# A change to a kernel

A Trainium2 kernel in Tile. Each change is traced through the code before it is run; then its result is given, and at the end why.

## The inputs

From the reference program:

~~~python
D_MODEL = 1024
BATCH = 1
SEQ = 256
DEPTH = 2
N_A_LAYERS = DEPTH // 2
N_B_LAYERS = DEPTH - N_A_LAYERS
M_HEADS = 4
M_DV = D_MODEL // M_HEADS
M_DK = M_DV // 2
M_CHUNK = 64
GATE_CAP = 15.0
M_QK_W = M_HEADS * M_DK
M_V_W = M_HEADS * M_DV
M_IN_COLS = 2 * M_QK_W + 2 * M_V_W + 2 * M_HEADS
M_SPLITS = [M_QK_W, 2 * M_QK_W, 2 * M_QK_W + M_V_W, 2 * M_QK_W + 2 * M_V_W, 2 * M_QK_W + 2 * M_V_W + M_HEADS]
A_HEAD_DIM = 64
A_Q_HEADS = D_MODEL // A_HEAD_DIM
A_KV_HEADS = 4
A_GROUP = A_Q_HEADS // A_KV_HEADS
WINDOW = 128
ROPE_DIM = A_HEAD_DIM // 4
ROPE_THETA = 500000.0
D_FF = 4 * D_MODEL
PLE_DIM = 256
LN_EPS = 1e-5
DEEPNORM_ALPHA = (2 * DEPTH) ** 0.25
DEEPNORM_BETA = (8 * DEPTH) ** -0.25
DEPTH_2 = 1
HEAD_DIM = 64
N_HEADS_NSA = 8
N_KV_NSA = 2
GROUP_NSA = N_HEADS_NSA // N_KV_NSA
N_HEADS_FOX = 8
MIX_WIDTH = (N_HEADS_NSA + N_HEADS_FOX) * HEAD_DIM
NSA_Q_W = N_HEADS_NSA * HEAD_DIM
NSA_KV_W = N_KV_NSA * HEAD_DIM
FOX_W = N_HEADS_FOX * HEAD_DIM
D_PLE = 256
def setup_inputs(seed=0):
    out = dict(first_inputs(seed))
    for name, value in second_inputs(seed + 1).items():
        if name != "x":
            out[name + "_2"] = value
    return out
def setup_inputs(seed=0):
    import zlib
    import numpy as np
    out = dict(_drawn_inputs(seed))
    spreads = {}
    factors = {'a_b_igate': 58.458,
     'a_head_norm_g': 8.0,
     'kv_b': 4.555,
     'b_b_q': 8.0,
     'b_sinks': 8.0,
     'ple_b_gate': 8.0,
     'ffn1_norm_2': 2.808,
     'q_norm_nsa_2': 4.938,
     'k_norm_cmp_2': 30.547,
     'k_norm_slc_2': 8.0,
     'k_norm_win_2': 8.0,
     'cmp_pos_k_2': 8.0,
     'cmp_pos_v_2': 25.809,
     'q_norm_fox_2': 4.44,
     'k_norm_fox_2': 3.766,
     'ffn2_norm_2': 4.224,
     'ple_gate_norm_2': 28.662,
     'ple_norm_2': 12.147,
     'out_norm_nsa_2': 3.624,
     'out_norm_fox_2': 3.8}
    for name, (base, spread) in spreads.items():
        noise = np.random.default_rng([zlib.crc32(name.encode()), seed]).standard_normal(out[name].shape)
        drawn = base * np.exp(spread * noise) if base else spread * noise
        out[name] = jnp.asarray(drawn.astype(out[name].dtype))
    for name, factor in factors.items():
        out[name] = (out[name] * factor).astype(out[name].dtype)
    return out
~~~

## The kernel

This version passes the check below. Parts that the changes do not touch are left out, as marked.

~~~python
import heapq
import math
from contextlib import ExitStack, contextmanager
from itertools import chain
import numpy as np
import concourse.bass as bass
import concourse.tile as tile
from concourse import mybir
from concourse._compat import with_exitstack
F32 = mybir.dt.float32
F32R = mybir.dt.float32r
BF16 = mybir.dt.bfloat16
# ... lines 13 to 16 left out
PSUM = bass.MemoryType.PSUM
SBUF = bass.MemoryType.SB
P = 128
D = 1024
S = 256
# ... lines 22 to 25 left out
RMS_EPS = 1e-6
ALPHA = (2 * 2) ** 0.25
DK = 128
TAIL = 3
C_ID, C_PRV, C_CAU, C_MT = 0, 128, 256, 384
C_INV = 512
C_CS2 = 528
C_CMN = 592
C_CM1 = 624
C_REP = 656
C_BLK = 784
C_SEL = 792
C_PAIR = 794
C_GRP = 798
C_W = 800
def _tables():
    t = np.zeros((P, C_W), np.float32)
    r = np.arange(P)
    t[:, C_ID:C_ID + P] = np.eye(P)
    t[:, C_CAU:C_CAU + P] = np.where(r[None, :] <= r[:, None], 0.0, NEG)
    t[:, C_PRV:C_PRV + P] = np.where(r[None, :] > r[:, None], 0.0, NEG)
    t[:, C_MT:C_MT + P] = np.where(r[:, None] <= r[None, :], 0.0, -NEG)
    half = np.arange(8, dtype=np.float32)
    inv1 = np.power(np.float32(500000.0), -half * np.float32(2.0 / 16)).astype(np.float32)
    t[:, C_INV:C_INV + 16] = np.tile(inv1, 2)[None, :]
    inv2 = np.power(np.float32(500000.0), -np.arange(0, 16, 2, dtype=np.float32) / np.float32(16)).astype(np.float32)
    for k in range(NT):
        pos = (k * P + r).astype(np.float32)
        ang = pos[:, None] * inv2[None, :]
        t[:, C_CS2 + 16 * k:C_CS2 + 16 * k + 16] = np.tile(np.cos(ang), 2)
        t[:, C_CS2 + 32 + 16 * k:C_CS2 + 48 + 16 * k] = np.tile(np.sin(ang), 2)
        ok = (16 * np.arange(16)[None, :] + 31 <= (k * P + r)[:, None]) & (np.arange(16)[None, :] < 15)
        t[:, C_CMN + 16 * k:C_CMN + 16 * k + 16] = np.where(ok, 0.0, NEG)
        t[:, C_CM1 + 16 * k:C_CM1 + 16 * k + 16] = ok
    gn, hn = np.arange(32), np.arange(P)
    t[:32, C_REP:C_REP + P] = (gn[:, None] % 16 == hn[None, :] % 16) & (gn[:, None] // 16 == hn[None, :] // 64)
    t[:, C_BLK:C_BLK + 8] = (r[:, None] // 16) == np.arange(8)[None, :]
    row = (r % 64)[:, None]
    t[:, C_SEL:C_SEL + 2] = (row < 8) & (row % 2 == np.arange(2)[None, :])
    t[:, C_PAIR:C_PAIR + 4] = (row < 8) & (row // 2 == np.arange(4)[None, :])
    t[:, C_GRP:C_GRP + 2] = (r[:, None] // 16) == np.arange(2)[None, :]
    return t
class _Engine:
    def __init__(self, sched, key, eng):
        self._s, self._key, self._eng = sched, key, eng
    def __getattr__(self, method):
        return lambda *a, **k: self._s.record(self._key, self._eng, method, a, k)
class _Op:
    __slots__ = ("eng", "call", "cost", "seq", "prio", "need", "users", "ready", "tiles", "table", "end", "dma", "alts", "cols")
# ... lines 75 to 80 stand in the diff
    WINDOW = 900
    STEAL = 1500.0
    TICK = 10240 / 3
    SWITCH = 1500.0
    def __init__(self, tc):
        self.tc, nc = tc, tc.nc
        self.ops, self.off = [], 0.0
        self.tensor = _Engine(self, "PE", nc.tensor)
        self.vector = _Engine(self, "DVE", nc.vector)
        self.scalar = _Engine(self, "ACT", nc.scalar)
        self.gpsimd = _Engine(self, "POOL", nc.gpsimd)
        self.sync = _Engine(self, "SP", nc.sync)
        self.tag_of, self.bufs, self.reserve = {}, {}, {}
        self.order = {}
        self.hist = {}
        self.masks = {}
        self.held = None
    def tile(self, pool, shape, dtype, tag, name, bufs, reserve=None):
        t = pool.tile(shape, dtype, tag=tag, name=name, bufs=bufs)
        ap = t[tuple(slice(None) for _ in shape)]
        self.tag_of[ap.name] = tag
        self.bufs[tag], self.reserve[tag] = bufs, reserve
        return ap
    @contextmanager
    def glue(self, cost=None):
        self.held = []
        yield
        calls, self.held = self.held, None
        self.add("PE", calls, cost)
    def parts(self, ap):
        if ap.space == PSUM:
            return (0,)
        pat = ap.ap
        key = (pat, ap.offset)
        if key not in self.masks:
            off = np.array([ap.offset % pat[0][0]])
            for st, n in pat[1:]:
                off = (off[:, None] + st * np.arange(n)[None, :]).reshape(-1)
            self.masks[key] = tuple(np.unique(off // self.GRAIN).tolist())
        return self.masks[key]
    def record(self, eng, obj, method, args, kw):
        if self.held is not None and eng == "PE":
            self.held.append((obj, method, args, kw))
            return None
        return self.add(eng, [(obj, method, args, kw)])
    def add(self, eng, calls, cost=None):
        op = _Op()
        op.eng, op.call, op.seq = eng, calls, len(self.ops)
        op.prio = op.seq
        preds, tiles, read, wrote = set(), [], {}, {}
        for _, _, args, kw in calls:
            out = kw.get("out", args[0] if args else None)
            accum = kw.get("accum_out")
            for a in list(args) + list(kw.values()):
                if not isinstance(a, bass.AP) or a.space not in (PSUM, SBUF):
                    continue
                w = a is out or a is accum
# ... lines 138 to 140 left out
        for name in tiles:
# ... lines 142 to 145 left out
            for p in rd:
                if p in h and h[p][0] is not None:
                    preds.add(h[p][0])
            for p in wr:
                if p in h:
                    if h[p][0] is not None:
                        preds.add(h[p][0])
                    preds.update(h[p][1])
            for p in rd:
                o, r = h.get(p, (None, ()))
                h[p] = (o, r + (op.seq,))
            for p in wr:
                h[p] = (op.seq, ())
        op.tiles, op.need, op.users, op.ready = tiles, len(preds), [], 0.0
        for p in preds:
            self.ops[p].users.append(op.seq)
        op.table, op.dma, op.cols = None, None, 0.0
        op.cost, op.alts = sum(self.cost(op, c) for c in calls), {}
        if cost is not None:
            op.cost = cost
        self.ops.append(op)
        return op
    def also(self, call, key, method, *args, **kw):
        obj = {"DVE": self.vector, "POOL": self.gpsimd, "ACT": self.scalar}[key]._eng
        alt = _Op()
        alt.eng, alt.dma, alt.table, alt.cols = key, None, None, 0.0
        c = (obj, method, args, kw)
        call.alts[key] = ([c], self.cost(alt, c))
    def cost(self, op, call):
        _, method, args, kw = call
        out = kw.get("out", args[0] if args else None)
        size = lambda a: int(np.prod(a.shape[1:]))
        if op.eng == "PE":
            rhs = args[2] if method == "matmul" else args[1]
            n = size(rhs)
            if method == "transpose":
                op.cols += 2 * n * args[1].shape[0] / 128
                return 2.0 + max(n, 64) * 0.84
            passes = 4.0 if rhs.dtype == F32 or (rhs.dtype == F32R and n < 256) else 1.0
            op.cols += n * passes * rhs.shape[0] / 128
            if rhs.dtype == F32:
                n = max(n, size(args[1]))
            return 2.0 + max(n, 32) * passes / 2.4
        if op.eng == "SP":
            op.dma = float(np.prod(out.shape)) * 4.0
            return 450.0
        n = size(out)
        src = [a for a in list(args) + list(kw.values()) if isinstance(a, bass.AP) and a is not out]
        psum = any(a.space == PSUM for a in src)
        if op.eng == "ACT":
            if method == "activation":
                op.table = ACT_SETS.get(args[2].name)
            extra = sum(isinstance(kw.get(k), bass.AP) for k in ("bias", "scale", "accum_out"))
            return n / 1.2 + (51 if psum else 93) + 93 * extra
        if op.eng == "POOL":
            return 230 + 165.0 * n if kw.get("op") == ALU.pow else 100 + (1.8 if method == "tensor_tensor" else 0.9) * n
        if method in ("tensor_reduce", "bn_stats"):
# ... lines 203 to 210 stand in the diff
        for o in ops:
            o.prio = at
            if o.eng == "PE":
                at += o.cost
            o.prio = at if o.eng != "PE" else at - o.cost
        after = {}
        touch = {}
        for o in ops:
            for t in o.tiles:
                if t in self.tag_of:
                    touch.setdefault(t, []).append(o.seq)
        for tag, seq in self.order.items():
            n = self.bufs[tag]
            for i in range(len(seq) - n):
                f = touch[seq[i + n]][0]
                for s in touch[seq[i]]:
                    if s < f:
                        after.setdefault(s, []).append(f)
        for o in reversed(ops):
            if o.eng != "PE" and o.users:
                o.prio = max(ops[u].prio for u in o.users)
# ... lines 232 to 238 stand in the diff
        left = {}
        for o in ops:
            for t in o.tiles:
                if t in self.tag_of:
                    left[t] = left.get(t, 0) + 1
        free = {tag: [0.0] * n for tag, n in self.bufs.items()}
        nxt = {tag: 0 for tag in self.order}
        held = set()
        at_of, need, ahead = {}, {}, {tag: [] for tag in self.order}
        span = {}
        for o in ops:
            for t in o.tiles:
                if t in self.tag_of:
                    span.setdefault(t, [o.seq, o.seq])[1] = o.seq
        for tag, seq in self.order.items():
            live, need[tag] = [], []
            for i, t in enumerate(seq):
                at_of[t] = i
                live = [x for x in live if x >= span[t][0]] + [span[t][1]]
                need[tag].append(len(live))
            if max(need[tag]) > self.bufs[tag]:
                raise RuntimeError(f"{tag}: {max(need[tag])} slots of {self.bufs[tag]} at {seq[need[tag].index(max(need[tag]))]}")
        def fits(tag, ts):
            ms = [at_of[t] for t in ts]
            if len(free[tag]) < len(ms):
                return False
            later = ahead[tag] + ms
            return all(need[tag][i] + sum(h > i for h in later) <= self.bufs[tag] for i in range(nxt[tag], max(ms)))
        engs = ("PE", "ACT", "DVE", "POOL", "SP")
        at = {e: 0.0 for e in engs}
        avail = {e: [] for e in engs}
        future = {e: [] for e in engs}
        blocked = {}
        dma_at, table, order = 0.0, None, []
        tick = [self.TICK, 2.0, 0.0]
        parked, done, front = [], [False] * len(ops), 0
        def push(o):
            if o.seq > front + self.WINDOW:
                heapq.heappush(parked, (o.seq, o.seq))
            else:
                heapq.heappush(future[o.eng], (o.ready, o.prio, o.seq))
        for o in ops:
            if o.need == 0:
                push(o)
        todo = len(ops)
        while todo:
            best = None
            for e in engs:
# ... lines 287 to 292 left out
                if best is None or s < best[0]:
                    best = (s, e)
            if best is None:
                raise RuntimeError("no order found: " + str({t: [ops[s].call[0][1] for _, s in b][:4] for t, b in blocked.items() if b}))
            now, e = best
            thief = None
            for x in ("POOL", "DVE", "ACT"):
                if at[x] > now or avail[x] or future[x] and future[x][0][0] <= now:
                    continue
                for src in ("DVE", "ACT"):
                    if src == x:
                        continue
                    wait = max(0.0, at[src] - now)
                    for p, s in sorted(avail[src]):
                        o = ops[s]
                        wait += o.cost
                        if x in o.alts and o.alts[x][1] + self.STEAL < wait and not any(t in self.tag_of and t not in held for t in o.tiles if t != o.call[0][2][0].name):
                            thief = (x, src, p, s)
# ... lines 311 to 315 left out
            if thief:
                e, src, p, s = thief
                avail[src].remove((p, s))
                heapq.heapify(avail[src])
                ops[s].eng = e
                ops[s].call, ops[s].cost = ops[s].alts[e]
                ops[s].alts = {}
                heapq.heappush(avail[e], (p, s))
            while future[e] and future[e][0][0] <= now:
                _, p, s = heapq.heappop(future[e])
# ... lines 326 to 331 left out
            else:
                _, s = heapq.heappop(avail[e])
# ... lines 334 to 338 left out
            for tag, ts in fresh.items():
                if not fits(tag, ts):
                    heapq.heappush(blocked.setdefault(tag, []), (o.prio, s))
                    ok = False
                    break
                late = max(late, sorted(free[tag])[len(ts) - 1])
            if not ok:
                continue
            if late > now:
                o.ready = late
                push(o)
                continue
            for t in o.tiles:
                tag = self.tag_of.get(t)
                if tag is None or t in held:
                    continue
                free[tag].remove(min(free[tag]))
                held.add(t)
                ahead[tag].append(at_of[t])
                seq = self.order[tag]
                moved = False
                while nxt[tag] < len(seq) and seq[nxt[tag]] in held:
                    nxt[tag] += 1
                    moved = True
                if moved:
                    for _, b in blocked.pop(tag, []):
                        ops[b].ready = max(ops[b].ready, now)
                        push(ops[b])
            cost = o.cost
            if e == "PE":
                while now >= tick[0]:
                    tick = [tick[0] + self.TICK, 1.0 if tick[2] >= 3060 else 2.0, 0.0]
                cost *= tick[1]
                tick[2] += o.cols
            if e == "ACT" and o.table is not None and o.table != table:
                cost += 1280.0
                table = o.table
            end = now + cost
            at[e] = end
            if o.dma is not None:
                dma_at = max(dma_at, now + 100.0) + o.dma / self.DMA_RATE
                end = dma_at + self.DMA_LAT
            o.end = end
            order.append((now, s))
            todo -= 1
            done[s] = True
            while front < len(ops) and done[front]:
                front += 1
            while parked and parked[0][0] <= front + self.WINDOW:
                v = ops[heapq.heappop(parked)[1]]
                v.ready = max(v.ready, now)
# ... lines 390 to 396 stand in the diff
            for t in o.tiles:
                if t in left:
                    left[t] -= 1
                    if left[t] == 0:
                        tag = self.tag_of[t]
                        free[tag].append(end + self.LAT)
                        ahead[tag].remove(at_of[t])
                        for _, b in blocked.pop(tag, []):
                            ops[b].ready = max(ops[b].ready, now)
                            push(ops[b])
        self.makespan = max(o.end for o in ops); print("predicted", self.makespan)
        self.order_list = order
        with self.tc.manual_schedule():
            for _, s in order:
                for obj, method, args, kw in ops[s].call:
                    getattr(obj, method)(*args, **kw)
class XT:
    def __init__(self, hi, lo):
        self.hi, self.lo = hi, lo
    def st(self, k, t):
        c = slice(t * P, (t + 1) * P)
        return self.hi[:, k, c], self.lo[:, k, c]
    def mv(self, k):
        return self.hi[:, k, :], self.lo[:, k, :]
self_end = object()
class Block:
    def __init__(self, ctx, tc, A, out, dbg):
        self.nc, self.A, self.out, self.dbg = Sched(tc), A, out, dbg or {}
        self.n = 0
        pool = lambda name, **kw: ctx.enter_context(tc.tile_pool(name=name, bufs=1, **kw))
        self.cp, self.wp, self.xp, self.sp = pool("cp"), pool("wp"), pool("xp"), pool("sp")
        self.pp = pool("pp", space=PSUM)
    def nm(self, s):
        self.n += 1
        return f"{s}_{self.n}"
    def const(self, w, name, dtype=F32, p=P):
        return self.cp.tile([p, w], dtype, name=name)[:, :]
    def _t(self, pool, w, tag, dtype, bufs, reserve, p=P):
        return self.nc.tile(pool, [p, w], dtype, tag, self.nm(tag), bufs, reserve)
    def nat(self, dtype=F32, w=1024):
        return self._t(self.xp, 1024, "nat", dtype, 9, 2)[:, :w]
    def hT(self, dtype=F32, w=512):
        return self.h2(dtype, w)
    def h2(self, dtype=F32, w=512):
        return self._t(self.xp, 512, "h2", dtype, 14, 3)[:, :w]
    def ps(self):
        return self._t(self.pp, 512, "ps", F32, 8, 2)
    def sm(self, tag, w, dtype=F32, bufs=2, p=P):
        return self._t(self.sp, w, tag, dtype, bufs, None, p)
# ... lines 446 to 450 left out
    def bcast(self, src, w):
        t = self._t(self.xp, 1024, "bc", F32, 2, None)[:, :w]
        self.nc.sync.dma_start(t, src.partition_broadcast(P))
# ... lines 454 to 457 left out
    def wsplit(self, src, hi, lo):
        nc = self.nc
        nc.also(nc.scalar.copy(hi, src), "DVE", "tensor_copy", hi, src)
        b = hi.bitcast(F32)
        nc.also(nc.vector.tensor_sub(lo, src, b), "POOL", "tensor_tensor", lo, src, b, op=ALU.subtract)
    def wload(self, src, na, nb, gain=None):
        nc = self.nc
        per = max(1, 1024 // nb)
        state = []
        def load():
# ... lines 468 to 470 left out
            for v in src if isinstance(src, list) else [src]:
# ... lines 472 to 475 left out
        def get(a):
# ... lines 477 to 480 left out
            if a0 not in parts:
# ... lines 482 to 486 left out
                if gain is None:
                    self.wsplit(raw[:, a0:a0 + m, :], hi, lo)
                for x in range(m if gain is not None else 0):
                    g = gain[:, a0 + x:a0 + x + 1]
                    nc.scalar.activation(hi[:, x, :], raw[:, a0 + x, :], AF.Identity, scale=g)
# ... lines 492 to 496 left out
    def wcols(self, W, c0, n, nk=NKD, per=None, gain=None):
        v = W.rearrange("(k p) n -> p k n", p=P)
        per = per or min(nk, 2048 // n)
        fs = [self.wload(v[:, k0:k0 + min(per, nk - k0), c0:c0 + n], min(per, nk - k0), n, None if gain is None else gain[:, k0:k0 + per])
# ... lines 501 to 521 left out
    def go(*gens):
        for g in gens:
            for _ in g:
                pass
    @staticmethod
    def weave(*pairs):
        live = [[iter(g), n] for g, n in pairs]
        while live:
            for p in list(live):
                for _ in range(p[1]):
                    if next(p[0], self_end) is self_end:
                        live.remove(p)
                        break
    def lin(self, X, t, wf, n, evac):
        ps = self.ps()[:, :n]
        for k in range(NKD):
            self.mb(ps, X.st(k, t), wf(k), k == 0, k == NKD - 1)
            yield
        evac(ps)
    def split(self, src, hi, lo):
        self.nc.scalar.copy(hi, src)
        self.nc.vector.tensor_sub(lo, src, hi.bitcast(F32))
    def to_T(self, src, X, t, k0, nblk):
        c = slice(t * P, (t + 1) * P)
        for b in range(0, nblk, 4):
            m = min(4, nblk - b)
            ps = self.ps()[:, :m * P].rearrange("p (b t) -> p b t", b=m)
            with self.nc.glue():
                for j in range(m):
                    self.nc.tensor.transpose(ps[:, j, :], src[:, (b + j) * P:(b + j + 1) * P], self.ident)
            self.split(ps, X.hi[:, k0 + b:k0 + b + m, c], X.lo[:, k0 + b:k0 + b + m, c])
    def consts(self):
# ... lines 554 to 556 left out
        self.ident = self.tab[:, :P]
# ... lines 558 to 567 left out
    def rsqrt(self, dst, src, w):
        self.nc.gpsimd.tensor_tensor(dst, src, self.nhalf[:, :w], op=ALU.pow)
    def logsig(self, x, dst, w):
        nc = self.nc
        a, e, u, c = (self.sm("lg" + s, 16, bufs=1)[:, :w] for s in "aeuc")
        nc.vector.scalar_tensor_tensor(a, x, -1.0, x, op0=ALU.mult, op1=ALU.max)
        nc.scalar.activation(e, a, AF.Exp, scale=-1.0)
# ... lines 575 to 580 left out
    def layer_norm(self, y, g, b, dst):
        nc = self.nc
        st = self.sm("lnst", 12)[:, :].rearrange("p (a b) -> p a b", a=2)
        mv, rs = self.sm("lnmv", 2), self.sm("lnrs", 1)
# ... lines 585 to 591 left out
    def rms_norm(self, x, g, dst, w=D):
        nc = self.nc
        ss, rs = self.sm("rmss", 1), self.sm("rmrs", 1)
# ... lines 595 to 598 left out
    def proj_ple(self, l, W, res):
        nc = self.nc
        pn, hi, lo = self.h2(), self.h2(F32R), self.h2(F32R)
# ... lines 602 to 606 left out
        for t in range(NT):
            for g in range(2):
                ps = self.ps()
                self.gemm_b(ps, X, t, wf[g], range(2))
                nc.scalar.copy(res[t][:, g * 512:(g + 1) * 512], ps)
                yield
    def ffn(self, X, ups, dn, F, finish):
# ... lines 614 to 618 left out
        def newpair(i):
            hi, lo = self.hT(F32R), self.hT(F32R)
            hTs[i] = XT(*(a[:, :].rearrange("p (k t) -> p k t", k=2) for a in (hi, lo)))
            return hTs[i]
        def act(pss):
            r, h = self.h2(), self.h2()
# ... lines 625 to 631 left out
        def up_b(g0):
            wfs = [self.wcols(W, g0 * 512, 512) for W in ups]
            prs = [newpair(2 * g0 + j) for j in range(2)]
            def run(t):
                pss = [self.ps() for _ in ups]
# ... lines 637 to 642 left out
        def up_a(i):
# ... lines 644 to 655 left out
            nc.scalar.copy(r(pr.hi), h)
            nc.vector.tensor_sub(r(pr.lo), h, r(pr.hi).bitcast(F32))
        runs = [up_b(g) for g in range(nb // 2)]
# ... lines 659 to 661 left out
        accs = [[self.ps() for _ in range(2)] for _ in range(NT)]
# ... lines 663 to 689 left out
    def lin_tiles(self, X, W, groups, evac):
        for i0 in range(0, len(groups), 2):
            gs = groups[i0:i0 + 2]
            wfs = [self.wcols(W, c0, n) for c0, n in gs]
            for t in range(NT):
                for j, (c0, n) in enumerate(gs):
                    yield from self.lin(X, t, wfs[j], n, lambda ps: evac(t, i0 + j, ps))
# ... lines 697 to 712 left out
    def mlstm(self, X, xs, W, b_ig, b_fg, head_g, w_out, finish):
        nc = self.nc
        qk = []
        def qk_proj(i):
# ... lines 717 to 721 left out
            q = self.hT()
            nc.scalar.copy(q, ps)
# ... lines 724 to 727 left out
        gb = self.sm("gb", 8, bufs=1)
# ... lines 729 to 733 left out
        rg = self.h2()[:8, :S]
        nc.scalar.copy(rg, psg[:8, :S])
        psg = self.ps()
        for t in range(NT):
            nc.tensor.transpose(psg[:, t * 8:(t + 1) * 8], rg[:, t * P:(t + 1) * P], self.ident[:8, :8])
        G = self.sm("mlg", 16, bufs=1)
        nc.vector.tensor_add(G.rearrange("p (t c) -> p t c", t=2), psg[:, :16].rearrange("p (t c) -> p t c", t=2),
                             gb[:, None, :].to_broadcast([P, 2, 8]))
        nc.scalar.activation(G, G, AF.Tanh, scale=1.0 / 15.0)
        nc.vector.tensor_scalar_mul(G, G, 15.0)
        LF = self.sm("mllf", 16, bufs=1)
        self.logsig(G, LF, 16)
        psr = self.ps()
        for t in range(NT):
            nc.tensor.transpose(psr[:4, t * P:(t + 1) * P], G[:, t * 8:t * 8 + 4], self.ident)
            nc.tensor.transpose(psr[:4, S + t * P:S + (t + 1) * P], LF[:, t * 8 + 4:t * 8 + 8], self.ident)
        R = self.h2()[:4, :]
# ... lines 751 to 755 left out
        one = self.ones[:4, :]
# ... lines 757 to 761 left out
        m0 = self.sm("m0", 1, bufs=1)[:4, :]
# ... lines 763 to 767 left out
        for i, r in enumerate((c[:, b0], c[:, b1], cx[:, b0], m[:, b0], m[:, b1])):
            nc.tensor.transpose(psc[:, 4 * i:4 * i + 4], r, self.ident[:4, :4])
        cols = self.sm("mcol", 20, bufs=1)
        nc.vector.tensor_copy(cols[:, :12], psc[:, :12])
        nc.scalar.activation(cols[:, 12:20], psc[:, 12:20], AF.Exp, scale=-1.0)
# ... lines 773 to 775 left out
        def score(h):
            pg = self.ps()[:, :384]
            mmul = nc.tensor.matmul
            mmul(pg[:, 0:S], self.ident[:4, h:h + 1].to_broadcast([4, P]), g, start=True, stop=False, skip_group_check=True)
            mmul(pg[:, S:384], self.ident[:4, h:h + 1].to_broadcast([4, P]), g[:, b1], start=False, stop=False, skip_group_check=True)
            mmul(pg[:, 0:P], self.id16, self.mt16, start=False, stop=False, skip_group_check=True)
            mmul(pg[:, S:384], self.id16, self.mt16, start=False, stop=True, skip_group_check=True)
            dm = self.h2()[:, :384]
            for i, cc in enumerate((0, 8, 4)):
                nc.scalar.activation(dm[:, i * P:(i + 1) * P], pg[:, i * P:(i + 1) * P], AF.Exp, scale=-1.0, bias=cols[:, cc + h:cc + h + 1])
# ... lines 786 to 790 left out
            pm = self.hT()[:, :384]
            nc.vector.scalar_tensor_tensor(pm, pss, DK ** -0.5, dm, op0=ALU.mult, op1=ALU.mult)
            Ps.append(pm)
        def all_scores():
            for h in range(4):
                score(h)
                yield
        vs = [self.nat(), self.nat()]
        v = self.lin_tiles(X, W, [(D, 512), (D + 512, 512)], lambda t, i, ps: nc.scalar.copy(vs[t][:, i * 512:(i + 1) * 512], ps))
# ... lines 800 to 802 left out
        def ogate(t, i, ps):
            c = slice(i * 512, (i + 1) * 512)
            og = self.h2()
# ... lines 806 to 816 left out
    def mlstm_read(self, Ps, vs, cols, hz):
# ... lines 818 to 823 left out
        rr = self.sm("mrr", 8, bufs=1)
        dsb = self.sm("mdn", 8, bufs=1)
# ... lines 826 to 828 left out
        nc.vector.reciprocal(rr, rr)
        for t in range(NT):
            st = self.sm("mst", 24)[:, :].rearrange("p (h c) -> p h c", h=4)
            mv = self.sm("mmv", 8)[:, :].rearrange("p (h c) -> p h c", h=4)
            nums = []
            for hp in range(2):
# ... lines 835 to 847 left out
                yield
            r4 = rr[:, 4 * t:4 * t + 4]
            v4 = self.sm("mv4", 4)
# ... lines 851 to 858 left out
            yield
    def out_proj(self, Y, t, wfs, finish):
        pss = [self.ps() for _ in range(2)]
        for k0 in (0, 4):
            for g in range(2):
                for k in range(k0, k0 + 4):
                    self.mb(pss[g], Y.st(k, t), wfs[g](k), k == 0, k == NKD - 1)
                    yield
# ... lines 867 to 869 left out
    def rope(self, x, cos, sin, H):
        nc = self.nc
        x16 = x[:, :, 0:16]
        a = self.sm("rpa", 128)[:, :16 * H].rearrange("p (h c) -> p h c", h=H)
# ... lines 874 to 878 left out
    def rope_tables(self):
        nc = self.nc
        pi = self.sm("rpi", NT, I32, bufs=1)
        nc.sync.dma_start(pi, self.A["positions"].rearrange("o (t p) -> p (o t)", p=P), allow_slow_non_contiguous=True)
        pf = self.sm("rpf", NT, bufs=1)
        nc.vector.tensor_copy(pf, pi)
        ang, k, r = (self.sm("rt" + s, 32, bufs=1) for s in "akr")
# ... lines 886 to 899 left out
        a = self.sm("rta2", 32, bufs=1)
        nc.vector.scalar_tensor_tensor(a, r, -1.0, r, op0=ALU.mult, op1=ALU.max)
        nc.vector.tensor_scalar(a, a, -1.0, math.pi / 2, op0=ALU.mult, op1=ALU.add)
        cos, sin = self.sm("rcos", 32, bufs=1), self.sm("rsin", 32, bufs=1)
# ... lines 904 to 906 left out
    def attend(self, t, q, k, pv, band=False, row=None, sink=None, gate=None):
# ... lines 908 to 911 left out
        for il in ([0, 1, 2, 3],) if t == 0 else ([0, 1], [2, 3]):
            n = len(il)
            sl = lambda a: a.rearrange("p (j i) -> p j i", j=2)[:, :, il[0]:il[0] + n]
            nm, den = sl(self.sm("anm", 8, bufs=4)), sl(self.sm("den", 8, bufs=4))
            banks = [self.ps()[:, :].rearrange("p (n s) -> p n s", n=n) for _ in range(2)]
            with nc.glue():
                for j, ps in enumerate(banks):
# ... lines 919 to 922 left out
                    if row is not None:
                        row(ps, il, j, w)
            with nc.glue():
                for m, i in enumerate(il):
                    for j in range(2):
                        mm(banks[j][:, m, :], q(i, j), k(i, j)[:, 0:w], start=False, stop=m == n - 1, skip_group_check=True)
            yield
            for j in range(2):
                nc.vector.tensor_reduce(nm[:, j, :], banks[j], axis=AX.X, op=ALU.max)
            if sink is None:
# ... lines 933 to 935 left out
            es = [self.h2() for _ in range(2)]
            e3 = [e.rearrange("p (n s) -> p n s", n=n) for e in es]
            for j in range(2):
                for m in range(n):
                    nc.scalar.activation(e3[j][:, m, :], banks[j][:, m, :], AF.Exp, scale=0.125, bias=nm[:, j, m:m + 1], accum_out=den[:, j, m:m + 1])
            if sink is not None:
                sx = sl(self.sm("asx", 8, bufs=4))
                nc.vector.tensor_sub(sx, nm, sl(sink))
                nc.scalar.activation(sx, sx, AF.Exp)
                nc.vector.tensor_add(den, den, sx)
            nc.vector.reciprocal(den, den)
            if gate is not None:
                nc.vector.tensor_mul(den, den, sl(gate))
            eTs = []
            for j in range(2):
# ... lines 951 to 953 left out
                with nc.glue():
                    for x in range(4):
                        nc.tensor.transpose(pt[:, x * P:(x + 1) * P], es[j][:, x * P:(x + 1) * P], self.ident)
                eT = self.h2()
                nc.scalar.copy(eT, pt)
# ... lines 959 to 962 left out
            yield
    def swa(self, X, xs, finish, proj):
# ... lines 965 to 967 left out
        sk = self.sm("sink", H, bufs=1)
# ... lines 969 to 971 left out
        kvn = [self.hT(), self.hT()]
        kT = self.hT()[:, :].rearrange("p (g s) -> p g s", g=2)
        qT = {}
        Y = self.new_xT()
        def do_kv(t, ps):
# ... lines 977 to 979 left out
            for g in range(2):
                nc.tensor.transpose(pt[:, g, :], kvn[t][:, g * P:(g + 1) * P], self.ident)
            nc.scalar.copy(kT[:, :, t * P:(t + 1) * P], pt)
        def do_q(t, g, ps):
            if t == 0:
                qT[g] = [self.hT()[:, :].rearrange("p (i s) -> p i s", i=2) for _ in range(2)]
            q = self.h2()
# ... lines 987 to 990 left out
            for i in range(4):
                nc.tensor.transpose(pt[:, i, :], q[:, i * P:(i + 1) * P], self.ident)
            for j in range(2):
                nc.scalar.copy(qT[g][j][:, :, t * P:(t + 1) * P], pt[:, 2 * j:2 * j + 2, :])
        def att(g, t):
# ... lines 996 to 1000 left out
            yield from self.attend(t, lambda i, j: qT[g][i // 2][64 * j:64 * j + 64, i % 2, t * P:(t + 1) * P],
# ... lines 1002 to 1004 left out
        def both(W, c0, evac):
            w = self.wcols(W, c0, 512)
            for t in range(NT):
                yield from self.lin(X, t, w, 512, lambda ps: evac(t, ps))
# ... lines 1009 to 1019 left out
    def residual_ln(self, xs, g_ap, b_ap, alpha):
        blk, nc = self, self.nc
        class Fin:
            X = None
            out = None
            def __call__(f, t, pss):
                if f.X is None:
# ... lines 1027 to 1037 left out
    def ple1(self, xs, X, l, proj):
# ... lines 1039 to 1041 left out
        def evac(t, i, ps):
            c = slice(i * 512, (i + 1) * 512)
            z = self.h2()
# ... lines 1045 to 1081 left out
    def block2(self, xs):
# ... lines 1083 to 1087 left out
        class Fin:
            def __init__(f, hs, scale, gain):
                f.hs, f.scale, f.gain, f.out, f.X = hs, scale, gain, [], None
            def __call__(f, t, pss):
                h = self.nat()
                for i in range(2):
                    c = slice(i * 512, (i + 1) * 512)
                    prev = f.hs[t][:, c]
                    for ps, scale in pss[i] if isinstance(pss[i], list) else [(pss[i], f.scale)]:
                        nc.vector.scalar_tensor_tensor(h[:, c], ps, scale, prev, op0=ALU.mult, op1=ALU.add)
                        prev = h[:, c]
                f.out.append(h)
                if f.X is None:
# ... lines 1101 to 1109 left out
        for t in range(NT):
            self.dump("h2", t, f2.out[t])
# ... lines 1112 to 1118 left out
        def evac(t, i, ps):
            c = slice(i * 512, (i + 1) * 512)
            z = self.h2()
# ... lines 1122 to 1130 left out
    def head_norm(self, src, H, dst, pairs=False):
        nc = self.nc
        sq = self.h2()[:, :64 * H].rearrange("p (h d) -> p h d", d=64)
        ss = self.sm("hnss", 8)[:, :H]
        nc.scalar.activation(sq, src, AF.Square)
# ... lines 1136 to 1138 left out
        if pairs:
            nc.vector.tensor_mul(dst.rearrange("p (i j) d -> p j i d", j=2), src.rearrange("p (j i) d -> p j i d", j=2),
                                 ss.rearrange("p (j i) -> p j i", j=2)[:, :, :, None].to_broadcast([P, 2, 4, 64]))
        else:
            nc.vector.tensor_mul(dst, src, ss[:, :, None].to_broadcast([P, H, 64]))
    def mixer(self, X, finish, proj):
# ... lines 1145 to 1149 left out
        for i, n in enumerate(("q_norm_nsa_2", "k_norm_slc_2", "k_norm_win_2")):
# ... lines 1151 to 1156 left out
        nc.scalar.copy(sel, self.tab[:, C_SEL:C_SEL + 2])
# ... lines 1158 to 1165 left out
        qT = [self.hT()[:, :].rearrange("p (i s) -> p i s", i=2) for _ in range(2)]
        kT = self.hT()[:, :].rearrange("p (b s) -> p b s", b=2)
        u = [self.nat(), self.nat()]
        gates = [a[:, 768:792].rearrange("p (h b) -> p h b", b=3) for a in u]
        fl = self.sm("flx", 16, bufs=1)
        Y = self.new_xT()
        def to_heads(q, dsts, t, g):
            pt = self.ps()[:, :].rearrange("p (i s) -> p i s", i=4)
            with nc.glue():
                for i in range(4):
                    nc.tensor.transpose(pt[:, i, :], q[:, i * P:(i + 1) * P], self.ident)
            for j in range(2):
                nc.scalar.activation(dsts[j][:, :, t * P:(t + 1) * P], pt[:, 2 * j:2 * j + 2, :], AF.Identity, scale=gcol[:, g:g + 1])
        def to_keys(k, b, t, g):
            pt = self.ps()[:, :P]
            nc.tensor.transpose(pt, k, self.ident)
            nc.scalar.activation(kT[:, b, t * P:(t + 1) * P], pt, AF.Identity, scale=gcol[:, g:g + 1])
        def evac1(t, i, ps):
            if i == 0:
                q = self.h2()
# ... lines 1186 to 1188 left out
            else:
                nc.scalar.copy(u[t][:, 0:512], ps)
# ... lines 1191 to 1195 left out
        def evac3(t, ps):
            nc.scalar.copy(u[t][:, 512:768], ps[:, :256])
            g = u[t][:, 768:792]
            nc.scalar.activation(g, ps[:, 256:280], AF.Exp, scale=-1.0)
            nc.vector.tensor_scalar_add(g, g, 1.0)
            nc.vector.reciprocal(g, g)
# ... lines 1202 to 1206 left out
        def forget_rows():
            lf = self.sm("flg", 16, bufs=1)
            self.logsig(fl, lf, 16)
            x = self.h2()[:, :144]
# ... lines 1211 to 1215 left out
            with nc.glue():
                for t in range(NT):
                    nc.tensor.transpose(psr[:72, t * P:(t + 1) * P], x3[:, t, :], self.ident)
            cum = self.h2()[:72, :]
# ... lines 1220 to 1227 left out
            nc.scalar.copy(R, c4)
            nc.vector.tensor_sub(R[64:72, :, :], c4[64:72, :, :], R[64:72, :, :].bitcast(F32))
            return R
        banks = [self.ps()[:, :].rearrange("p (i s) -> p i s", i=4) for _ in range(NT)]
        tok = lambda t: lambda i, j: qT[i // 2][64 * j:64 * j + 64, i % 2, t * P:(t + 1) * P]
        def nsa(t, br):
            gt = self.sm("sgt", 8)
# ... lines 1235 to 1239 left out
            yield from self.attend(t, tok(t), lambda i, j: kT[64 * j:64 * j + 64, br, :], pv, gate=gt)
        def compressed(t, kcT, vblk):
            op = banks[t]
            sc = self.h2()[:, :P]
# ... lines 1244 to 1251 left out
            yield
            mx, dn = self.sm("cmx", 8), self.sm("cdn", 8)
            nc.vector.tensor_reduce(mx, sc3, axis=AX.X, op=ALU.max)
            nc.vector.tensor_sub(sc3, sc3, mx[:, :, None].to_broadcast([P, 8, 16]))
            nc.scalar.activation(sc, sc, AF.Exp, scale=0.125)
            nc.vector.tensor_reduce(dn, sc3, axis=AX.X, op=ALU.add)
            nc.vector.reciprocal(dn, dn)
# ... lines 1259 to 1262 left out
            nc.tensor.transpose(pt, sc, self.ident)
            scT = self.h2()[:, :P]
            nc.scalar.copy(scT, pt)
# ... lines 1266 to 1268 left out
            yield
            rms[t][0] = to_out(op, t, 0)
        rms = [[None, None], [None, None]]
        def to_out(op, t, k0):
            c = slice(t * P, (t + 1) * P)
            self.split(op, Y.hi[:, k0:k0 + 4, c], Y.lo[:, k0:k0 + 4, c])
            sq = self.h2()
            nc.scalar.activation(sq.rearrange("p (i s) -> p i s", i=4), op, AF.Square)
            ss, rs = self.ps()[:, 0:1], self.sm("mrs", 1, bufs=4)
# ... lines 1278 to 1283 left out
        qf = [self.hT()[:, :].rearrange("p (i s) -> p i s", i=2) for _ in range(2)]
        kf = [self.hT()[:, :].rearrange("p (i s) -> p i s", i=2) for _ in range(2)]
        vf = self.nat()
        def evac_fox(t, dsts, g, ps):
            q = self.h2()
            self.head_norm(hd(ps), 8, hd(q))
            to_heads(q, dsts, t, g)
        def fox(t, R):
# ... lines 1292 to 1295 left out
            def pv(il, b, eT):
                for m, i in enumerate(il):
# ... lines 1298 to 1301 left out
            yield from self.attend(t, lambda i, j: qf[i // 2][64 * j:64 * j + 64, i % 2, c], lambda i, j: kf[i // 2][64 * j:64 * j + 64, i % 2, :],
                                   pv, row=row)
            rms[t][1] = to_out(op, t, 4)
        def out(t, ws):
            pss = [[], []]
            for r in range(2):
                for g in range(2):
                    ps = self.ps()
                    for k in range(4 * r, 4 * r + 4):
                        self.mb(ps, Y.st(k, t), ws[g](k), k == 4 * r, k == 4 * r + 3)
                        yield
                    pss[g].append((ps, rms[t][r]))
            finish(t, pss)
        def both(c0, evac):
            w = self.wcols(W, c0, 512)
            for t in range(NT):
                yield from self.lin(X, t, w, 512, lambda ps: evac(t, ps))
        def small():
            v = W.rearrange("(k p) n -> p k n", p=P)
            w = [self.wload([v[:, k0:k0 + 4, 1024:1304], v[:, k0:k0 + 4, 2840:2848]], 4, 288) for k0 in (0, 4)]
            for t in range(NT):
                yield from self.lin(X, t, lambda k: w[k // 4](k % 4), 288, lambda ps: evac3(t, ps))
        self.go(both(0, lambda t, ps: evac1(t, 0, ps)), small())
        self.weave((both(512, lambda t, ps: evac1(t, 1, ps)), 2), (chain(nsa(0, 1), nsa(1, 1)), 1))
        R = forget_rows()
        self.weave((both(1304, lambda t, ps: evac_fox(t, qf, 3, ps)), 3), (nsa(0, 0), 1))
        self.weave((both(1816, lambda t, ps: evac_fox(t, kf, 4, ps)), 3), (nsa(1, 0), 1))
        res = []
        values = both(2328, lambda t, ps: nc.scalar.copy(vf[:, t * 512:(t + 1) * 512], ps))
        self.weave((values, 1), (self.compress(u, gcm, res), 1))
        self.weave((proj, 2), (fox(0, R), 1))
        self.go(compressed(0, *res))
        ws = [self.wcols(A["w_out_pairs"], g * 512, 512, gain=gcol[:, 5:13]) for g in range(2)]
        self.weave((out(0, ws), 2), (chain(compressed(1, *res), fox(1, R)), 1))
        self.go(out(1, ws))
    def compress(self, u, gcm, res):
        nc, A = self.nc, self.A
        kinds = (("cmp_k_w1_2", "cmp_k_w2_2", "posT_k"), ("cmp_v_w1_2", "cmp_v_w2_2", "posT_v"))
        bs = []
        for kind, (_, _, pn) in enumerate(kinds):
            pos = self.sm("cposT", 16)
            nc.sync.dma_start(pos, A[pn])
            blk = self.h2()[:, :].rearrange("p (j g n) -> p j g n", j=16, g=2)
            nc.gpsimd.memset(blk, 0.0)
            T2 = self.h2()[:, :].rearrange("p (g s) -> p g s", g=2)
            pt = self.ps()[:, :].rearrange("p (g s) -> p g s", g=2)
            for t in range(NT):
                dup = self.sm("cdup", S)[:, :].rearrange("p (g a d) -> p g a d", g=2, a=2)
                nc.vector.tensor_copy(dup, u[t][:, kind * 128:kind * 128 + 128].rearrange("p (g d) -> p g d", g=2)[:, :, None, :].to_broadcast([P, 2, 2, 64]))
                with nc.glue():
                    for g in range(2):
                        nc.tensor.transpose(pt[:, g, t * P:(t + 1) * P], dup[:, g, :, :].rearrange("p a d -> p (a d)"), self.ident)
            nc.vector.tensor_copy(T2[0:64, :, :], pt[0:64, :, :])
            nc.vector.tensor_copy(T2[64:128, :, 0:S - 1], pt[64:128, :, 1:S])
            nc.gpsimd.memset(T2[64:128, :, S - 1:S], 0.0)
            for g in range(2):
                for jh in range(2):
                    sv = T2[:, g, 16 * jh:16 * jh + 240].rearrange("p (n j l) -> p j n l", n=15, l=2)[:, :, :, 0]
                    nc.vector.tensor_add(blk[:, 8 * jh:8 * jh + 8, g, 0:15], sv, pos[:, 8 * jh:8 * jh + 8][:, :, None].to_broadcast([P, 8, 15]))
            bs.append(blk.rearrange("p j g n -> p j (g n)"))
            yield
        hid = self.ps()[:, :256]
        views = [A[k[0]][0].rearrange("(k p) n -> p k n", p=P) for k in kinds]
        for j0 in range(0, 16, 8):
            w1 = []
            for v in views:
                w = self._t(self.wp, 2048, "wr", F32, 3, None).rearrange("p (j n) -> p j n", j=8)
                nc.sync.dma_start(w, v[:, j0:j0 + 8, :])
                w1.append(w)
            for j in range(8):
                with nc.glue(256 * 4 / 2.4 + 50):
                    for kind in range(2):
# ... lines 1374 to 1393 stand in the diff
            with nc.glue():
                for f in range(2):
                    nc.tensor.matmul(ps, hT[:, f, :], w2[:, f, :], start=f == 0, stop=f == 1)
            if kind == 0:
                sq, ss = self.sm("cx", P, bufs=3)[:32, :64], self.sm("cmss", 1)[:32, :]
                nc.scalar.activation(sq, ps, AF.Square, accum_out=ss)
                nc.vector.tensor_scalar(ss, ss, 1.0 / 64, RMS_EPS, op0=ALU.mult, op1=ALU.add)
                nc.gpsimd.tensor_tensor(ss, ss, self.nhalf[:32, 0:1], op=ALU.pow)
                sg = self.sm("cmsg", 2)[:32, :]
                nc.vector.tensor_scalar(sg, self.tab[:32, C_GRP:C_GRP + 2], ss, None, op0=ALU.mult)
                kn = self.sm("cx", P, bufs=3)[:32, :].rearrange("p (a d) -> p a d", a=2)
                for a in range(2):
                    nc.vector.scalar_tensor_tensor(kn[:, a, :], ps, sg[:, a:a + 1], gcm, op0=ALU.mult, op1=ALU.mult)
                pk = self.ps()[:, :32]
                nc.tensor.transpose(pk, kn.rearrange("p a d -> p (a d)"), self.ident[:32, :32])
                kcT = self.sm("kcT", 32, bufs=1)
                nc.scalar.copy(kcT, pk)
                res.append(kcT)
            else:
                vc = self.sm("cx", P, bufs=3)[:32, :64]
                nc.vector.tensor_copy(vc, ps)
                pv = self.ps()[:, :64]
                nc.tensor.matmul(pv, self.tab[:32, C_REP:C_REP + P], vc, start=True, stop=True)
                vb = self.hT()
                nc.vector.tensor_mul(vb[:, :].rearrange("p (i j d) -> p j i d", j=2, d=64), pv[:, None, None, :].to_broadcast([P, 2, 4, 64]),
                                     self.tab[:, C_BLK:C_BLK + 8].rearrange("p (j i) -> p j i", j=2)[:, :, :, None].to_broadcast([P, 2, 4, 64]))
                res.append(vb)
@with_exitstack
def kernel_body(ctx: ExitStack, tc: tile.TileContext, A, out, dbg=None):
    b = Block(ctx, tc, A, out, dbg)
    xs, _ = b.block1()
    b.block2(xs)
    b.nc.run()
_INS = [
    'x', 'positions', 'a_w_in', 'a_b_igate', 'a_b_fgate', 'a_head_norm_g', 'a_w_out', 'kv_w', 'kv_b', 'b_w_q',
    'b_b_q', 'b_sinks', 'b_b_o', 'mix_ln_g', 'mix_ln_b', 'mlp_w_up', 'mlp_w_down', 'mlp_ln_g', 'mlp_ln_b',
    'ple_w_gate', 'ple_b_gate', 'ple_w_proj', 'ffn1_norm_2', 'ffn1_wg_2', 'ffn1_wu_2', 'ffn1_wd_2',
    'mix_norm_2', 'w_in_2', 'b_forget_2', 'q_norm_nsa_2', 'k_norm_cmp_2', 'k_norm_slc_2', 'k_norm_win_2',
    'cmp_k_w1_2', 'cmp_k_w2_2', 'cmp_v_w1_2', 'cmp_v_w2_2',
    'ffn2_norm_2', 'ffn2_wg_2', 'ffn2_wu_2',
    'ffn2_wd_2', 'ple_gate_norm_2', 'ple_w_gate_2', 'ple_w_proj_2', 'ple_norm_2',
]
def _layouts(inputs):
    f = lambda a, k: np.ascontiguousarray(a.reshape(S, k, P).transpose(2, 1, 0).reshape(P, k * S))
    p = [inputs["p"][0, 0], inputs["p"][1, 0], inputs["p_2"][0, 0]]
    g = lambda a: np.ascontiguousarray(a[0].reshape(16, P).T)
    pairs = lambda a: a.reshape((-1, 2, 4, 64) + a.shape[1:]).swapaxes(1, 2).reshape(a.shape)
    w_out = inputs["w_out_2"][0]
    one = np.ones(16, np.float32)
# ... lines 1443 to 1455 left out
def kernel(**inputs):
# ... lines 1457 to 1461 left out
    for name, a in [(n, np.ascontiguousarray(inputs[n])) for n in _INS] + list(_layouts(inputs).items()):
        arrays[f"in_{name}_dram"] = a
        A[name] = nc.dram_tensor(f"in_{name}_dram", a.shape, mybir.dt.from_np(a.dtype), kind="ExternalInput").ap()
    out = nc.dram_tensor("out_0_dram", (1, S, D), F32, kind="ExternalOutput").ap()
# ... lines 1466 to 1469 left out
~~~

## The check

Each version is built for the chip and then run in the instruction-level simulator with its race detector on. The run must end, and the outputs must be finite and agree with the reference within bounds. A version can fail by a data race, a semaphore race, a deadlock, NaN or inf, wrong values, a read of memory that it has not written, or a refusal by the build. The simulator fills memory that was never written with NaN and refuses most reads of bytes that still belong to an earlier tile. Tile gives a tile its slot at its first write; tiles of one tag take their slots in the order in which the code first writes them, while other ready work may be reordered; a deadlock over slots is found when the kernel is built. The race detector takes semaphore waits and drains, with what follows from them, as order. Queue order serves between TensorE's matmuls and transposes, except in the row-tile case below; on another engine it does not order a compute instruction's write after an earlier compute instruction's read, whatever the distance. It also counts as data races, when nothing orders them, two engines on one PSUM bank and 32-partition quadrant, reads included; two matmuls from different row tiles of one tiling mode into one bank and quadrant; and two Pool instructions in which different Q7 cores both read or both write the same 16 partitions, the cores being counted from each operand's start partition. A wait on an engine's compute instruction covers its earlier compute instructions. Most reads of SBUF or PSUM bytes last written under another tensor's name are refused, padding included.

## Change 1, to the kernel above

~~~diff
--- before.py
+++ after.py
@@ -75,6 +75,7 @@
 ACT_SETS = {"Exp": "exp", "Tanh": "exp", "Sigmoid": "sig", "Silu": "silu", "Ln": "ln", "Sin": "trig"}
 class Sched:
     LAT = 200.0
+    SELF = 125.0
     DMA_LAT = 2000.0
     DMA_RATE = 345.0
     GRAIN = 64
@@ -203,8 +204,10 @@
             return size(src[0]) / 0.96 + 68
         if method == "tensor_tensor_scan":
             return 2 * n / 0.96 + 68
+        if method == "reciprocal":
+            return n * 6.7 + 65
         if method in ("tensor_copy", "tensor_scalar", "tensor_scalar_mul", "tensor_scalar_add") and not psum:
-            return n * 0.52 + 65
+            return n * 0.52 + 65 * len(src)
         return n / 0.96 + 68
     def due_times(self):
         ops, at = self.ops, 0.0
@@ -232,7 +235,7 @@
             lat = self.LAT if o.dma is None else self.DMA_LAT + o.dma / self.DMA_RATE
             for u in o.users + after.get(o.seq, []):
                 v = ops[u]
-                o.prio = min(o.prio, v.prio - o.cost - (0.0 if v.eng == o.eng else lat))
+                o.prio = min(o.prio, v.prio - o.cost - (lat if v.eng != o.eng else 0.0 if o.eng == "PE" else self.SELF))
     def run(self):
         ops = self.ops
         self.due_times()
@@ -390,7 +393,8 @@
                 heapq.heappush(future[v.eng], (v.ready, v.prio, v.seq))
             for u in o.users:
                 v = ops[u]
-                v.ready = max(v.ready, end if v.eng == e and o.dma is None else end + self.LAT)
+                lag = self.LAT if v.eng != e or o.dma is not None else 0.0 if e == "PE" else self.SELF
+                v.ready = max(v.ready, end + lag)
                 v.need -= 1
                 if v.need == 0:
                     push(v)
@@ -1374,20 +1378,23 @@
                         nc.tensor.matmul(hid[64 * kind:64 * kind + 32, :], bs[kind][:, j0 + j, :], w1[kind][:, j, :],
                                          start=j0 + j == 0, stop=j0 + j == 15, skip_group_check=True)
                 yield
-        hn, ex = self.h2()[:, :256], self.h2()[:, :256]
-        for kind in range(2):
+        hn = self.h2()[:, :256]
+        ex, hT2 = self.sm("cex", P, bufs=1), self.sm("chid", P, bufs=1)
+        pths = [self.ps()[:, :64] for _ in range(2)]
+        for kind, pth in enumerate(pths):
             r = slice(64 * kind, 64 * kind + 32)
-            nc.scalar.activation(ex[r, :], hid[r, :], AF.Exp, scale=-1.0)
-            nc.vector.tensor_scalar_add(ex[r, :], ex[r, :], 1.0)
-            nc.vector.reciprocal(ex[r, :], ex[r, :])
-            nc.vector.tensor_mul(hn[r, :], hid[r, :], ex[r, :])
-            pth = self.ps()[:, :64]
+            nc.scalar.copy(hn[r, :], hid[r, :])
             with nc.glue():
                 for f in range(2):
                     nc.tensor.transpose(pth[:, f * 32:(f + 1) * 32], hn[r, f * P:(f + 1) * P], self.ident[r, r])
-            hT = self.sm("chid", 64)
-            nc.vector.tensor_copy(hT, pth)
-            hT = hT.rearrange("p (f c) -> p f c", f=2)
+            nc.scalar.activation(ex[:, 64 * kind:64 * kind + 64], pth, AF.Exp, scale=-1.0)
+        nc.vector.tensor_scalar_add(ex, ex, 1.0)
+        nc.vector.reciprocal(ex, ex)
+        for kind, pth in enumerate(pths):
+            nc.vector.tensor_mul(hT2[:, 64 * kind:64 * kind + 64], pth, ex[:, 64 * kind:64 * kind + 64])
+        yield
+        for kind in range(2):
+            hT = hT2[:, kind * 64:kind * 64 + 64].rearrange("p (f c) -> p f c", f=2)
             w2 = self.sm("cx", P, bufs=3)[:, :].rearrange("p (f d) -> p f d", f=2)
             nc.sync.dma_start(w2, A[kinds[kind][1]][0].rearrange("(f p) d -> p f d", p=P))
             ps = self.ps()[:32, :64]
~~~

### Trace

1. The diff, in order.
   - `SELF = 125.0`: a new constant on `Sched`.
   - `cost`: a `reciprocal` case, and `65 * len(src)` for the fast DVE methods.
   - `due_times`: same-engine latency becomes `SELF`, except on PE.
   - `run`: the same lag is applied to `v.ready`.
   - `compress`: the SiLU moves from before the transpose to after it. `ex` leaves tag `h2` for a new tag `cex` ([128,128], bufs=1). `chid` goes from 64 columns × 2 slots to 128 × 1. Two `ps` tiles, `pths`, live together, and a `yield` is added.

2. Cost code. `src` is bound before the DVE branch, so `len(src)` is defined there. For `tensor_scalar_add(ex, ex, 1.0)` the filter `a is not out` drops the in-place operand, so `src` is empty and the cost is 128*0.52 = 66.6. That is positive and harmless. `any(...)` over an empty list gives False, and `size(src[0])` belongs only to the untouched reduce branch. The new lines compute finite numbers.

3. Lag expressions. `self.LAT if v.eng != e or o.dma is not None else 0.0 if e == "PE" else self.SELF` parses as nested conditionals. A DMA gets LAT, PE to PE gets 0, and another engine to itself gets 125. `v.ready` still takes the maximum, and `v.need` still falls once per predecessor. Can a changed order place a consumer before its producer? No: `push(v)` runs only at `v.need == 0`, reached after every predecessor has been appended to `order`. The emitted sequence stays topological over the recorded dependences.

4. Can the new order deadlock over slots? A first toucher passes `fits`, which keeps room for every earlier tile of the tag, and waits until a modelled slot is free. A slot is freed only once `left[t]` reaches 0, so all accessors of the old tile are already emitted. A slot wait in the emitted program therefore points backwards. Real semaphores come from Tile's dependence tracking, not from these estimated times. An estimate cannot remove a wait.

5. PSUM slots at the new point. `order` holds a tag's tiles in sequence and `need` counts live spans. The `weave` of `values` and `compress` goes 1:1. `values` yields 2 × 8 = 16 times. `compress` yields 2 times in the kind loop, then 16 times for j, so 18 precede the new code. `values` has therefore ended. Live at `pths`: `banks[0]`, `banks[1]`, `pths[0]` and either `hid` or, after its last copy, `pths[1]`, which makes four of eight. After the muls the pths end; then `ps` and `pk` (kind 0) or `ps` and `pv` (kind 1) join the two banks, for at most four. The check against 8 does not raise here.

6. Transposes, kind 0: `r` = 0:32, f = 0 reads `hn[0:32, 0:128]` into `pth[:, 0:32]`, and f = 1 reads columns 128:256 into `pth[:, 32:64]`. Kind 1: `r` = 64:96, with `self.ident[r, r]` a true 32×32 identity. Each output is [128,32]. Do two row tiles (0 and 64) meet in one bank? `pths` holds two separate `ps` tiles, live together and thus in different banks, so no. Within one pth both transposes share a row tile, and nothing accumulates, so the second one clearing bits loses no data.

7. Who writes what is read? `nc.scalar.copy(hn[r, :], hid[r, :])` writes all 256 columns of exactly the 32 rows transposed. The `hid` rows 0:32 and 64:96 come from the matmuls at `hid[64 * kind:64 * kind + 32, :]`. Rows 32:64 of `hn` stay unwritten and unread. `pth` columns 0:64 are written on all 128 partitions. The two Exp instructions write `ex[:, 0:64]` and `ex[:, 64:128]`, so the full-width add and reciprocal meet no unwritten byte. The two muls fill `hT2` over the same halves before `hT` reads them.

8. Bank conflicts between engines. ACT reads pth0 while PE may write pth1: those are different banks. DVE reads `pths[0]` in the mul, and ACT read the same bank in the Exp. The path is Exp 0 and Exp 1 → add → reciprocal → mul through `ex`, so ACT has finished both banks before either mul. ACT reads `hid` only after the last matmul, a data dependence; the second hid copy has no PE writer left against it. A later tenant of a pth bank waits for the release, which depends on the DVE mul.

9. Scheduler grains against the slices: `GRAIN` is 64 elements and the row of `ex` is 128. Kind 0 is grain 0 and kind 1 is grain 1, and the add touches both. So `add` records the right predecessors. `hn` is tracked by columns without partitions, which only adds an order of kind 1's copy after kind 0's transposes.

10. Operand legality. `tensor_mul(hT2[...], pth, ex[...])` has one PSUM tensor and one SBUF tensor; the Trainium skill's PSUM page forbids only two PSUM inputs. All three start at partition 0. The Exp reads PSUM fp32 and writes SBUF, which ScalarE may do. The DVE add and reciprocal run in place in SBUF, and a same-engine read after write needs a semaphore by the vector-engine page; Tile generates it.

11. Values. Before, silu(x) = x / (1 + exp(-x)) was formed and then transposed. Now x is transposed and the same expression applied elementwise, on fp32. The moved form adds no larger argument than the old formula did on the same `hid` numbers. The layout agrees: column 64*kind + 32*f + c, and `hT = hT2[:, kind * 64:kind * 64 + 64]` viewed as f=2 gives `hT[:, f, :]` = [128,32], contracted with `w2[:, f, :]` [128,64] into `ps` [32,64].

12. Space. `chid` keeps 512 bytes per partition (2×256 became 1×512) and `cex` adds 512. `h2` has a fixed 14 slots and loses one user. The total cannot be formed because several pool lines are left out; the growth is half a KiB. One slot suffices for each of `cex` and `chid`, as the printed code makes one tile of each.

13. Pool neighbours. No Pool instruction is added or removed, but the order around them may shift. Slot reuse on bytes touched by `gpsimd.memset(T2[64:128, ...])` and other Pool work is held by Tile's releases, whatever the estimated order.

14. Weighing. No certain fault was found. The riskiest new access is the DVE read of `pths[0]` in the bank that ACT read for Exp; the chain through `ex`, closed by `nc.vector.reciprocal(ex, ex)` over both halves, orders it. What remains is the globally changed order and the unseen space total. The forecast is a pass.

Verdict before the run: it passes the check (chance of passing: 90 in 100).

### Result

The version passed the check.

## Why change 1 passed

A near version failed with a data race:

~~~text
PsumBankConflict: PSUM bank conflict (core 0): PE WRITE(ps_1514_1593) and the earlier PE WRITE(ps_1514_1593) both use PSUM bank 3, partitions 0-31, and nothing orders them: the earlier instruction is PE instruction #5199 and engine PE is only synchronized with PE instructions through #5197. PSUM collision: two Tensor Engine matmuls from different row tiles (stationary operands at SBUF partitions 0 and 64, tiling mode 32x128) write the same PSUM bank quadrant (partitions 0-127 and 0-127) without ordering. The PE array runs different row tiles of one tiling mode concurrently; on trn2 this is NRT error 1004 (PSUM_COLLISION) at 4 or more fp32 columns per matmul and silently wrong sums at 1-2 col [cut]
~~~

From that version to this one:

~~~diff
--- before.py
+++ after.py
@@ -1380,16 +1380,17 @@
                 yield
         hn = self.h2()[:, :256]
-        pth = self.ps()[:, :P]
-        for kind in range(2):
+        ex, hT2 = self.sm("cex", P, bufs=1), self.sm("chid", P, bufs=1)
+        pths = [self.ps()[:, :64] for _ in range(2)]
+        for kind, pth in enumerate(pths):
             r = slice(64 * kind, 64 * kind + 32)
             nc.scalar.copy(hn[r, :], hid[r, :])
             with nc.glue():
                 for f in range(2):
-                    nc.tensor.transpose(pth[:, kind * 64 + f * 32:kind * 64 + (f + 1) * 32], hn[r, f * P:(f + 1) * P], self.ident[r, r])
-        ex, hT2 = self.sm("cex", P, bufs=1), self.sm("chid", P, bufs=1)
-        nc.scalar.activation(ex, pth, AF.Exp, scale=-1.0)
+                    nc.tensor.transpose(pth[:, f * 32:(f + 1) * 32], hn[r, f * P:(f + 1) * P], self.ident[r, r])
+            nc.scalar.activation(ex[:, 64 * kind:64 * kind + 64], pth, AF.Exp, scale=-1.0)
         nc.vector.tensor_scalar_add(ex, ex, 1.0)
         nc.vector.reciprocal(ex, ex)
-        nc.vector.tensor_mul(hT2, pth, ex)
+        for kind, pth in enumerate(pths):
+            nc.vector.tensor_mul(hT2[:, 64 * kind:64 * kind + 64], pth, ex[:, 64 * kind:64 * kind + 64])
         yield
         for kind in range(2):
~~~

The easiest place to break is the pair of transposes per kind. With `r = slice(64 * kind, 64 * kind + 32)`, kind 0 works from SBUF partitions 0-31 and kind 1 from 64-95, which are two row tiles, and each output covers partitions 0-127.

The line that keeps them apart is `pths = [self.ps()[:, :64] for _ in range(2)]`. Both tiles stay live until the muls, so they sit in different banks. The glued pair inside one `pth` shares a row tile.

The near version had one `pth = self.ps()[:, :P]` and put kind 1 in columns 64 to 127 of it. Its message reports one tile, bank 3, with stationary operands at partitions 0 and 64; the earlier write is PE instruction #5199, and PE is synchronized with its own instructions only through #5197. The message does not name source lines, but its operands at partitions 0 and 64 and its outputs over partitions 0-127 match the two kinds' transposes, which that version put into one tile. Disjoint columns did not help.

The deciding rule is in the message and agrees with the Trainium skill's PSUM page: different row tiles of one tiling mode may not write one bank and quadrant at once, and software must order them. Queue order does not. The message calls it error 1004 on trn2; no chip was run.

The kernel before the change took a separate `self.ps()` per kind. Splitting Exp and the muls by `pth` follows from the two tiles.

The trace in hindsight. The forecast was right. Step 6 decided it: it asks whether row tiles 0 and 64 meet in one bank and closes that with the two live `ps` tiles, which is exactly where the near version failed. Step 14 nevertheless ranks the DVE read of `pths[0]` as riskiest; the near run points to the step 6 writes. Step 13 goes too far in saying that no Pool instruction is added or removed: the diff changes no Pool call, but `wsplit` gives its `tensor_sub` a POOL alternative through `also`, and `run` moves such work by estimated times, which the change alters. Recounted: 16 yields of `values` against 18 of `compress`, at most four banks live of 8; `chid` 512 bytes before and after, `cex` 512 more. The pass settles for this build the unseen space total of step 12 and the reordered schedule of steps 4 and 13. Step 12 rested on left-out pool lines, steps 4 and 13 partly on Tile's release handling.

To carry over. When transposes of one tiling mode whose operands start in different 32-partition row groups are regrouped, check that each row tile writes its own live PSUM tile or that a wait or drain orders them, because disjoint columns of one bank and PE queue order do not protect them.
